# A change to a kernel

A Trainium2 kernel in raw Bass for eight cores. Each change is traced through the code before it is run; then its result is given, and at the end why.

## The inputs

From the reference program:

~~~python
D_MODEL = 1024
BATCH = 8
SEQ = 2048
DEPTH = 1
DEC_BATCH = 128
DEC_SEQ = 1
PAST_LEN = 16384
MIX = D_MODEL
POOL_WIDTH = MIX // 2
POOL_WINDOWS = (2, 4, 8, 16)
POOL_GROUPS = len(POOL_WINDOWS)
POOL_GROUP_W = POOL_WIDTH // POOL_GROUPS
POOL_HIST = max(POOL_WINDOWS) - 1
CONV_CH = MIX - POOL_WIDTH
CONV_K = 31
CONV_HIST = CONV_K - 1
IN_COLS = POOL_WIDTH + 2 * CONV_CH
N_MEM = 256
MEM_HEADS = 4
MEM_HEAD_DIM = D_MODEL // MEM_HEADS
D_FF = -(-8 * D_MODEL // (3 * 256)) * 256
EPS = 1e-6
def setup_inputs(seed: int = 0) -> dict:
    key = jax.random.key(seed)
    ks = jax.random.split(key, 32)
    f32 = jnp.float32
    def nrm(k, shape, scale=1.0):
        return jax.random.normal(k, shape, f32) * scale
    def gain(k, shape):
        return 1.0 + 0.05 * jax.random.normal(k, shape, f32)
    return {
        "x_prompt": nrm(ks[0], (BATCH, SEQ, D_MODEL)),
        "x_sample": nrm(ks[1], (DEC_BATCH, DEC_SEQ, D_MODEL)),
        "mem_prompt": nrm(ks[2], (BATCH, N_MEM, D_MODEL)),
        "state_pool": nrm(ks[3], (DEPTH, DEC_BATCH, POOL_HIST, POOL_WIDTH)),
        "state_conv": nrm(ks[4], (DEPTH, DEC_BATCH, CONV_HIST, CONV_CH), 0.5),
        "cache_mem_k": nrm(ks[5], (DEPTH, DEC_BATCH, N_MEM, MEM_HEADS, MEM_HEAD_DIM)),
        "cache_mem_v": nrm(ks[6], (DEPTH, DEC_BATCH, N_MEM, MEM_HEADS, MEM_HEAD_DIM)),
        "g_mix": gain(ks[7], (DEPTH, D_MODEL)),
        "w_in": nrm(ks[8], (DEPTH, D_MODEL, IN_COLS), D_MODEL ** -0.5),
        "pool_map_w": nrm(ks[9], (DEPTH, POOL_GROUPS, POOL_GROUP_W, POOL_GROUP_W), POOL_GROUP_W ** -0.5),
        "pool_map_b": nrm(ks[10], (DEPTH, POOL_WIDTH), 0.02),
        "pool_scale": gain(ks[11], (DEPTH, POOL_WIDTH)),
        "conv_dw_w": nrm(ks[12], (DEPTH, CONV_K, CONV_CH), CONV_K ** -0.5),
        "conv_dw_b": nrm(ks[13], (DEPTH, CONV_CH), 0.02),
        "conv_ln_g": gain(ks[14], (DEPTH, CONV_CH)),
        "conv_ln_b": nrm(ks[15], (DEPTH, CONV_CH), 0.02),
        "w_out": nrm(ks[16], (DEPTH, MIX, D_MODEL), MIX ** -0.5),
        "g_attn": gain(ks[17], (DEPTH, D_MODEL)),
        "g_mem": gain(ks[18], (DEPTH, D_MODEL)),
        "w_q": nrm(ks[19], (DEPTH, D_MODEL, D_MODEL), D_MODEL ** -0.5),
        "w_k": nrm(ks[20], (DEPTH, D_MODEL, D_MODEL), D_MODEL ** -0.5),
        "w_v": nrm(ks[21], (DEPTH, D_MODEL, D_MODEL), D_MODEL ** -0.5),
        "w_o": nrm(ks[22], (DEPTH, D_MODEL, D_MODEL), D_MODEL ** -0.5),
        "g_ffn": gain(ks[23], (DEPTH, D_MODEL)),
        "w_gate": nrm(ks[24], (DEPTH, D_MODEL, D_FF), D_MODEL ** -0.5),
        "w_up": nrm(ks[25], (DEPTH, D_MODEL, D_FF), D_MODEL ** -0.5),
        "w_down": nrm(ks[26], (DEPTH, D_FF, D_MODEL), D_FF ** -0.5),
        "g_final": gain(ks[27], (D_MODEL,)),
    }
~~~

## The kernel

This version passes the check below. Parts that the changes do not touch are left out, as marked.

~~~python
from contextlib import ExitStack
import numpy as np
import concourse.bass as bass
import concourse.mybir as mybir
from concourse.bass_utils import run_bass_kernel_spmd
F32 = mybir.dt.float32
BF16 = mybir.dt.bfloat16
AF = mybir.ActivationFunctionType
ALU = mybir.AluOpType
AX = mybir.AxisListType
D = 1024
SEQ = 2048
NS = 16
# ... lines 14 to 16 left out
POOL_W = (2, 4, 8, 16)
# ... lines 18 to 21 left out
QT = ((0, 1), (2,), (3,), (4,))
# ... lines 23 to 29 left out
C_GMIX, C_GATT, C_GFFN, C_GMEM, C_GFIN = 0, 8, 16, 24, 32
C_PB, C_PS, C_CB, C_LG, C_LB = 40, 44, 48, 52, 56
C_EPS, C_L16 = 60, 61
# ... lines 33 to 39 left out
STAGE = {e: s for s, es in {
    "sample_sums": ("win_sp", "win_s", "ect", "ect_sum", "cy_s"),
    "softmax_stats": ("mx", "nb", "rc", "mx_s", "nb_s", "rc_s"),
    "norm_rstd": ("lnv", "rstd", "tln", "trs", "s_ln", "s_rstd"),
# ... lines 44 to 56 left out
    def up(self, name, *key, by=1):
        stage = STAGE.get(name, name)
        if stage not in self.sem:
            self.sem[stage] = self.es.enter_context(self.nc.semaphore(stage))
        self.count[stage] = self.count.get(stage, 0) + by
        self.value[(name,) + key] = self.sem[stage], self.count[stage]
        return self.sem[stage], by
    def dma(self, name, *key):
        return self.up(name, *key, by=16)
    def at(self, *key):
        return (None, 1) if self.counting else self.value[key]
# ... lines 68 to 75 left out
    def take(self, freed_by, skip=(), tag=None):
        while self.next in skip:
            self.next = (self.next + 1) % 8
        b = self.next
        self.next = (b + 1) % 8
        old = self.freed_by.get(b)
        self.freed_by[b] = freed_by
        self.of[tag or freed_by] = b
        return b, old
def hcol(t):
    return 16 if t == 4 else TILES[t][0]
def norm_cols(key):
    if key[0] == "mem":
        return 0, NMEM
    if key[0] == "n2":
        return ATT[key[1]], 512
    return TILES[key[1]]
NORMS = ([("n1", 0), ("n1", 1), ("n1", 2), ("n1", 3), ("mem", 0), ("n1", 4)] + [("n2", a) for a in range(4)]
         + [("n3", t) for t in FFN_TILES] + [("n4", t) for t in FFN_TILES])
NORM_BEFORE = {k: NORMS[i - 1] for i, k in enumerate(NORMS) if i}
FFN_STEPS = [(bk, t, j) for bk in range(NBK) for t in FFN_TILES for j in range(BLOCKS[bk][1])]
TILE_STEPS = [(bk, t) for bk in range(NBK) for t in FFN_TILES]
# ... lines 98 to 104 stand in the diff
    return t <= 2
def acc_of(key):
    return 1 if key == ("n4", 0) else 2 if key[0] == "mem" else 0
def acc_before(key):
    before = [k for k in NORMS[:NORMS.index(key)] if acc_of(k) == acc_of(key) and adder(k) != "sums"]
    return before[-1] if before else None
def p_slot(n):
    return n % 2 if n < 4 else (2, 0, 1)[(n - 4) % 3]
P_BEFORE = {n: max([i for i in range(n) if p_slot(i) == p_slot(n)], default=None) for n in range(NU)}
def build_program():
    nc = bass.Bass("TRN2", target_bir_lowering=False)
    def din(name, shape):
        return nc.dram_tensor(name, list(shape), F32, kind="ExternalInput").ap()
    def dout(name, shape):
        return nc.dram_tensor(name, list(shape), F32, kind="ExternalOutput").ap()
    x_d = din("x", [128, 8, NT])
    mem_d = din("mem", [128, 8, NMEM])
    sp_d = din("sp", [128, 4, 15, NS])
    sc_d = din("sc", [128, 4, 30, NS])
    ck_d = din("ck", [NS, 128, 8, NMEM])
    cv_d = din("cv", [NS, 128, 2, D])
    w_in_d = din("w_in", [128, 12, 8, 128])
# ... lines 127 to 143 left out
    with ExitStack() as es:
# ... lines 145 to 152 left out
        X = buf(0, 66048, F32, "p (k t) -> p k t", k=8)
        H = buf(66048, 33024, BF16, "p (k t) -> p k t", k=8)
        con = buf(99072, 1680, F32)
# ... lines 156 to 161 left out
        F = 103168
# ... lines 163 to 169 left out
        diag = buf(F + 79336, 8192, BF16, "p (g k j) -> p g k j", g=16, k=8)
# ... lines 171 to 175 left out
        mnt = H[:, 4:8, 1552:2064].rearrange("p i (j m) -> p i j m", j=2)
# ... lines 177 to 179 left out
        mem = buf(F + 32768, 8192, F32, "p (k m) -> p k m", k=8)
# ... lines 181 to 183 left out
        sq = buf(F + 102400, 4096, F32, "p (i x) -> p i x", i=2)
# ... lines 185 to 218 left out
        epsc = con[:, C_EPS:C_EPS + 1]
        def col(c, n=1):
            return con[:, c:c + n]
# ... lines 222 to 235 left out
        def tensor_program(e, S):
# ... lines 237 to 249 left out
            def norm_sum(key):
                n = norm_cols(key)[1]
                b = bank_for("lnv", *key)
                if adder(key) == "sums":
                    for k in range(8):
                        e.wait_ge(*S.at("sq", *key, k))
                        e.matmul(out=bank(b)[:, 0:n], lhsT=onesf, rhs=sq[:, k % 2, 0:n], start=(k == 0), stop=(k == 7)).then_inc(
                            *S.up("sums", *key, k))
                    return
                e.wait_ge(*S.at(adder(key), *key, 7))
                e.matmul(out=bank(b)[:, 0:n], lhsT=onesf, rhs=acc[acc_of(key)][:, 0:n], start=True, stop=True).then_inc(
                    *S.up("sum", *key))
# ... lines 262 to 269 left out
            def w_in_pair(t, j):
                n, h0 = TILES[t][1], hcol(t)
                rhs = [H[:, k, h0:h0 + n] for k in range(8)]
                if t == 0:
                    e.wait_ge(*S.at("w_in%d" % j))
                b = bank_for("glu", t, j)
                for k in range(8):
                    if j == 0:
                        e.wait_ge(*S.at("h", "n1", t, k))
                    i = e.matmul(out=bank(b)[:, 0:n], lhsT=w_in[:, 2 * j, k, :], rhs=rhs[k], start=(k == 0), stop=(k == 7))
                i.then_inc(*S.up("v_ps", t, j))
                b = bank_for("gr" if late(t) else "sig", t, j)
                group(bank(b)[:, 0:n], [(w_in[:, 2 * j + 1, k, :], rhs[k]) for k in range(8)]).then_inc(*S.up("g_ps", t, j))
# ... lines 283 to 302 left out
            def conv(q, cs=range(4)):
                for c in cs:
                    b = bank_for("cyv", QT[q][-1], c)
                    if q == 0 and c == 0:
                        e.wait_ge(*S.at("diag"))
                    e.wait_ge(*S.at("rc%d" % (c // 2), q, 3))
                    for k in range(8):
                        for h in range(4):
                            i = e.matmul(out=bank(b)[32 * h:32 * h + 32, :], lhsT=diag[:, 4 * c + h, k, :],
# ... lines 312 to 334 left out
            def memory_rows(js, w, name, ready):
                for j in js:
                    if j % 2 == 0 and name == "k":
                        e.wait_ge(*S.at("w_k%d" % (j // 2)))
                    if j == 0:
                        if name == "v":
                            e.wait_ge(*S.at(ready))
                        e.wait_ge(*S.at("h", "mem", 0, 7))
                    b = bank_for(name + "_st", j)
                    group(bank(b)[:, 0:256], [(w(k, j), mnt[:, k // 2, k % 2, :]) for k in range(8)]
# ... lines 345 to 415 left out
                vb = ring[:, (NS + k) % 3, :].rearrange("p (c n) -> p c n", c=2)
                for mc in range(2):
                    for h in range(4):
                        i = e.matmul(out=bank(7)[32 * h:32 * h + 16, 256:512], lhsT=pz[:, 2 * h + mc, 16 * k:16 * k + 16],
                                     rhs=vb[:, mc, h * 256:h * 256 + 256], start=(k == 0 and mc == 0),
                                     stop=(k == NS - 1 and mc == 1), skip_group_check=True)
                i.then_inc(*S.up("kv_used", NS + k))
            def sample_o_turn():
                b = bank_for("oT")
                e.wait_ge(*S.at("o_s"))
                for c in range(2):
                    i = e.transpose(out=bank16(b)[:, c, :], in_=o_s[:, c * 128:c * 128 + 128], identity=idb)
                i.then_inc(*S.up("to_ps"))
            def sample_out():
                b = bank_for("xs")
                e.wait_ge(*S.at("oT"))
                for d in range(8):
                    i = group(small(b)[:, d, :], [(w_o[:, i8, d * 128:(d + 1) * 128],
                                                   oT[:, i8 % 2, 32 * (i8 // 2):32 * (i8 // 2) + 16]) for i8 in range(8)])
                i.then_inc(*S.up("xs_ps"))
            e.wait_ge(*S.at("onesf"))
# ... lines 437 to 462 stand in the diff
            conv(1, (2, 3))
            w_out_part(0, range(8))
            w_out_part(1, range(8))
            ln_sums(2)
            norm_sum(("n1", 4))
            w_in_a(3)
            pool_map(1)
            w_in_pair(4, 0)
            w_in_pair(4, 1)
            conv(2)
            w_in_pair(4, 2)
            w_in_pair(4, 3)
            ln_sums(3)
            w_out_part(2, range(8))
            w_in_a(4)
            pool_map(2)
            b = bank_for("s_rstd")
            e.wait_ge(*S.at("s_acc"))
            e.matmul(out=bank(b)[:, 0:NS], lhsT=onesf, rhs=ss[:, 8, :], start=True, stop=True).then_inc(*S.up("s_sum"))
            conv(3)
            w_out_part(3, range(8))
# ... lines 484 to 496 left out
            for n in range(NU):
# ... lines 498 to 515 left out
                if n == 12:
                    norm_sum(("n3", 2))
# ... lines 518 to 543 left out
            for bk, (j0, nj) in enumerate(BLOCKS):
                for t in FFN_TILES:
                    for j in range(nj):
# ... lines 547 to 549 left out
                        if bk == 0 and t == 2 and j == 2:
                            norm_sum(("n3", 3))
# ... lines 552 to 554 left out
                        if bk == NBK - 1 and j == 0 and t in (4, 1, 0):
                            norm_sum(("n4", FFN_TILES[FFN_TILES.index(t) - 2]))
                        if j == 0 and pending:
                            down(*pending)
                        if bk == 0 and t == 3 and j == 1:
                            norm_sum(("n3", 4))
                        if bk == 0 and t == 4 and j == 0:
                            norm_sum(("n3", 1))
                        if bk == 0:
# ... lines 564 to 576 left out
                            if t == 1 and j == 2:
                                norm_sum(("n3", 0))
# ... lines 579 to 581 left out
            norm_sum(("n4", 1))
            norm_sum(("n4", 0))
        def scalar_program(e, S):
            def squares(key, k0, k1, ready):
                c0, n = norm_cols(key)
                src = mem if key[0] == "mem" else X
                for k in range(k0, k1):
                    if k == 0:
                        for r in ready:
                            e.wait_ge(*S.at(*r))
                    if k >= 2:
                        e.wait_ge(*S.at(adder(key), *key, k - 2 if adder(key) == "sums" else max(k - 2, 1)))
                    elif key in NORM_BEFORE:
                        e.wait_ge(*S.at(adder(NORM_BEFORE[key]), *NORM_BEFORE[key], 7))
                    e.activation(out=sq[:, k % 2, 0:n], in_=src[:, k, c0:c0 + n], func=AF.Square).then_inc(*S.up("sq", *key, k))
            def norm_rstd(key):
                n = norm_cols(key)[1]
                r, s = acc[acc_of(key)][:, 0:n], bank(B_("lnv", *key))[:, 0:n]
                if key[0] == "n1" and late(key[1]):
                    r = late_scale[key[1]]
                    if key[1] == 2:
                        s = s.rearrange("p (i x) -> p i x", i=2)
                if adder(key) == "sums":
                    e.wait_ge(*S.at("sums", *key, 7))
                else:
                    e.wait_ge(*S.at("sum", *key))
                e.activation(out=r, in_=s, func=AF.Ln, scale=1.0 / D, bias=epsc).then_inc(
                    *S.up("lnv", *key))
                e.wait_ge(*S.at("lnv", *key))
                e.activation(out=r, in_=r, func=AF.Exp, scale=-0.5).then_inc(*S.up("rstd", *key))
            def sigmoid(t, j):
                n = TILES[t][1]
                i = GATES.index((t, j))
                if late(t):
                    e.wait_ge(*S.at("gr", t, j))
                    e.activation(out=sg[:, i % 2, 0:n], in_=sg[:, i % 2, 0:n], func=AF.Sigmoid).then_inc(*S.up("sig", t, j))
                else:
                    e.wait_ge(*S.at("g_ps", t, j))
                    e.wait_ge(*S.at("glu", *GATES[i - 2]))
                    e.activation(out=sg[:, i % 2, 0:n], in_=bank(B_("sig", t, j))[:, 0:n], func=AF.Sigmoid).then_inc(
                        *S.up("sig", t, j))
            def a_copies(t):
                c0, n, o = PROMPT[t]
                for j in range(4):
                    e.wait_ge(*S.at("a_ps", t, j))
                    src = bank(B_("a_sb", t, j))
                    if j == 0:
                        e.wait_ge(*S.at("a_halo", Q_OF[t]))
                    e.activation(out=a[:, j, 15 + o:15 + o + n], in_=src[:, c0:c0 + n], func=AF.Copy).then_inc(
                        *S.up("a_sb", t, j))
            def conv_copy(q, cs=range(4)):
                for c in cs:
                    e.wait_ge(*S.at("conv_ps", q, c))
                    src = bank(B_("cyv", QT[q][-1], c))
# ... lines 636 to 638 left out
                    for t in QT[q]:
                        c0, n, o = PROMPT[t]
                        y0 = 264 * (t == 1) + c0
                        e.activation(out=H[:, 4 + c, hcol(t) + c0:hcol(t) + c0 + n], in_=src[:, o:o + n], func=AF.Identity,
                                     bias=col(C_CB + c))
                        e.activation(out=cy[:, c, y0:y0 + n], in_=src[:, o:o + n], func=AF.Identity, bias=col(C_CB + c)).then_inc(
# ... lines 645 to 649 left out
            def ln_squares(t):
                n, y0 = TILES[t][1], 264 * (t == 1)
                for c in range(4):
# ... lines 653 to 657 left out
                    e.activation(out=sqc[:, c, 0:n], in_=cy[:, c, y0:y0 + n], func=AF.Square).then_inc(*S.up("lsq", t, c))
# ... lines 659 to 684 left out
            def token_rstd(at):
                r = rs16[:, 4 * at:4 * at + 4]
                e.wait_ge(*S.at("tsum", at))
                e.activation(out=r, in_=bank(B_("tln", at))[:, 0:4], func=AF.Ln, scale=1.0 / D, bias=epsc).then_inc(
                    *S.up("tln", at))
                e.wait_ge(*S.at("tln", at))
                e.activation(out=r, in_=r, func=AF.Exp, scale=-0.5, bias=col(C_L16)).then_inc(*S.up("trs", at))
            def exps(n):
                e.wait_ge(*S.at("nb", n))
                if P_BEFORE[n] is not None:
                    e.wait_ge(*S.at("t_ps", P_BEFORE[n]))
                if n == 4:
                    e.wait_ge(*S.at("v_ps", 7))
                for h in range(4):
                    e.activation(out=pr[p_slot(n)][:, h * 256:(h + 1) * 256],
                                 in_=bank(B_("ex", n, h // 2 * 2 + 1))[:, (h % 2) * 256:(h % 2) * 256 + 256], func=AF.Exp,
                                 scale=rs16[:, n:n + 1], bias=stat[:, n % 3, 1, h:h + 1],
                                 accum_out=stat[:, n % 3, 2, h:h + 1]).then_inc(*S.up("ex", n, h))
            def turned(n):
                e.wait_ge(*S.at("t_ps", n))
                if n % 4 == 0 and n:
                    e.wait_ge(*S.at("av_ps", n // 4 - 1, 7))
# ... lines 707 to 723 stand in the diff
            squares(("n1", 3), 0, 4, [("x3a",)])
            sigmoid(2, 2)
            e.wait_ge(*S.at("x3b"))
            squares(("n1", 3), 4, 8, [])
            sigmoid(2, 3)
# ... lines 729 to 735 stand in the diff
            sigmoid(3, 0)
            ln_rstd(0)
# ... lines 738 to 743 stand in the diff
            conv_copy(1, (0, 1))
            mapped(0)
            mapped(1)
            conv_copy(1, (2, 3))
            ln_squares(2)
            squares(("n1", 4), 0, 8, [("x4",)])
            ln_rstd(2)
            norm_rstd(("n1", 4))
            a_copies(3)
            ln_silu(2)
            mapped(2)
            sigmoid(4, 0)
            sigmoid(4, 1)
            conv_copy(2)
            ln_squares(3)
            sigmoid(4, 2)
            sigmoid(4, 3)
            e.wait_ge(*S.at("xo", 0, 7))
            e.activation(out=ss[:, 0:8, :], in_=X[:, :, 0:NS], func=AF.Square).then_inc(*S.up("s_sq"))
            ln_rstd(3)
            ln_silu(3)
            a_copies(4)
            mapped(3)
            squares(("n2", 0), 0, 8, [("xo", 2, 7)])
# ... lines 768 to 788 left out
            for n in range(NU):
                exps(n)
                if n == 6:
                    squares(("n2", 3), 0, 8, [("xo", 0, 7), ("xo", 1, 7)])
                if n == 10:
                    squares(("n3", 2), 0, 8, [("xa", 0, 7)])
                if n >= 2:
                    turned(n - 2)
                if n < 3:
                    squares(("n2", 1), 3 * n, min(3 * n + 3, 8), [("xo", 3, 7)])
# ... lines 799 to 806 left out
                if n in (4, 5):
                    squares(("n2", 2), 4 * n - 16, 4 * n - 12, [("xo", 4, 7)])
# ... lines 809 to 812 left out
                if n == 13:
                    norm_rstd(("n3", 2))
# ... lines 815 to 818 left out
            for bk, (j0, nj) in enumerate(BLOCKS):
                for i, t in enumerate(FFN_TILES):
                    n = TILES[t][1]
                    for j in range(nj):
# ... lines 823 to 828 left out
                        if bk == 0:
                            if t == 2 and j == 0:
                                turned(15)
                            if t == 2 and j in (0, 1):
                                squares(("n3", 3), 4 * j, 4 * j + 4, [("xa", 1, 7)])
                            if t == 2 and j == 2:
                                norm_rstd(("n3", 3))
                            if t == 2 and j in (3, 4):
                                squares(("n3", 4), 4 * j - 12, 4 * j - 8, [("xa", 2, 7)])
                            if t == 3 and j == 1:
                                norm_rstd(("n3", 4))
                            if t == 3 and j in (3, 4):
                                squares(("n3", 1), 4 * j - 12, 4 * j - 8, [("xa", 3, 7)])
                            if t == 4 and j == 0:
                                norm_rstd(("n3", 1))
# ... lines 844 to 846 left out
                            if t == 1 and j == 0:
                                squares(("n3", 0), 0, 8, [("xs",)])
                            if t == 1 and j == 2:
                                norm_rstd(("n3", 0))
                        if bk == NBK - 1 and i >= 1 and j >= 1:
                            squares(("n4", FFN_TILES[i - 1]), 2 * j - 2, 2 * j, [("xf", bk, FFN_TILES[i - 1], 7)])
                        if bk == NBK - 1 and i >= 2 and j == 0:
                            norm_rstd(("n4", FFN_TILES[i - 2]))
            squares(("n4", 0), 0, 8, [("xf", NBK - 1, 0, 7)])
            norm_rstd(("n4", 1))
            norm_rstd(("n4", 0))
        def chunk_adds(e, S, key, k1, k2):
            n, name, t = norm_cols(key)[1], adder(key), acc[acc_of(key)]
            for k in range(k1, k2):
                if k == 1:
                    before = acc_before(key)
                    if before:
                        if before[0] == "n2":
                            e.wait_ge(*S.at("tsum", before[1]))
                        elif before[0] == "n1" and late(before[1]):
                            e.wait_ge(*S.at("sum", *before))
                        else:
                            e.wait_ge(*S.at("h", *before, 7))
                else:
                    e.wait_ge(*S.at(name, *key, k - 1))
                e.wait_ge(*S.at("sq", *key, k))
                e.tensor_tensor(out=t[:, 0:n], in0=sq[:, 0, 0:n] if k == 1 else t[:, 0:n], in1=sq[:, k % 2, 0:n],
                                op=ALU.add).then_inc(*S.up(name, *key, k))
        def vector_program(e, S):
            def norm_rows(key, gain, dst, src=None, ks=range(8)):
                c0, n = norm_cols(key)
                src = X if src is None else src
                e.wait_ge(*S.at("rstd", *key))
                for k in ks:
# ... lines 881 to 889 stand in the diff
                        e.wait_ge(*S.at("x2%s" % "ab"[k // 4]))
                    e.tensor_scalar(out=H[:, k, c0:c0 + n], in0=X[:, k, c0:c0 + n], scalar1=col(C_GMIX + k), scalar2=None,
                                    op0=ALU.mult).then_inc(*S.up("h", "n1", t, k))
            def by_scale(t, out, src):
                r = late_scale[t]
                if t == 2:
                    out, src = [v.rearrange("p (i x) -> p i x", i=2) for v in (out, src)]
                return e.tensor_tensor(out=out, in0=src, in1=r, op=ALU.mult)
            def gate(t, j):
                n, i = TILES[t][1], GATES.index((t, j))
                e.wait_ge(*S.at("g_ps", t, j))
                if j == 0:
                    e.wait_ge(*S.at("rstd", "n1", t))
                if i >= 2:
                    e.wait_ge(*S.at("glu", *GATES[i - 2]))
                by_scale(t, sg[:, i % 2, 0:n], bank(B_("gr", t, j))[:, 0:n]).then_inc(*S.up("gr", t, j))
            def a_late(t):
                c0, n, o = PROMPT[t]
                r = late_scale[t]
                for j in range(4):
                    e.wait_ge(*S.at("a_ps", t, j))
                    src = bank(B_("a_dv", t, j))
                    if t == 2 and j == 0:
                        e.wait_ge(*S.at("a_halo", 1))
                    if t == 0:
                        e.tensor_tensor(out=sp[:, j, 15, :], in0=src[:, 0:NS], in1=r[:, 0:NS], op=ALU.mult).then_inc(
                            *S.up("as", j))
                    out = a[:, j, 15 + o:15 + o + n]
                    if t == 2:
                        by_scale(t, out, src).then_inc(*S.up("a_dv", t, j))
                    else:
                        e.tensor_tensor(out=out, in0=src[:, c0:c0 + n], in1=r[:, c0:c0 + n], op=ALU.mult).then_inc(
                            *S.up("a_dv", t, j))
            def h1(t):
# ... lines 924 to 926 left out
                norm_rows(("n1", t), C_GMIX, lambda k: H[:, k, h0:h0 + n])
            def h3(t, ks=range(8)):
# ... lines 929 to 933 left out
                norm_rows(("n3", t), C_GFFN, lambda k: H[:, k, c0:c0 + n], ks=ks)
            def final(t):
                c0, n = TILES[t]
                norm_rows(("n4", t), C_GFIN, lambda k: X[:, k, c0:c0 + n])
            def glu(t, j):
                c0, n, o = PROMPT[t]
                e.wait_ge(*S.at("v_ps", t, j))
                e.wait_ge(*S.at("sig", t, j))
                v = bank(B_("glu", t, j))
                s = sg[:, GATES.index((t, j)) % 2, :]
                if late(t):
                    by_scale(t, s[:, 0:TILES[t][1]], s[:, 0:TILES[t][1]]).then_inc(*S.up("sr", t, j))
                    e.wait_ge(*S.at("sr", t, j))
                if t == 0:
                    if j == 0:
                        e.wait_ge(*S.at("g0"))
                    e.tensor_tensor(out=sc[:, j, 30, :], in0=v[:, 0:NS], in1=s[:, 0:NS], op=ALU.mult).then_inc(
                        *S.up("glu_s", j))
                if t >= 2:
                    e.wait_ge(*S.at("rc%d" % (j // 2), Q_OF[t] - 1, 3))
                    e.tensor_copy(out=G[:, j, 0:30], in_=G[:, j, 512:542]).then_inc(*S.up("g_halo", t, j))
                if t == 4:
                    e.tensor_tensor(out=gl[:, j, :], in0=v[:, 480:512], in1=s[:, 480:512], op=ALU.mult).then_inc(
                        *S.up("gl", j))
                if t >= 2:
                    e.wait_ge(*S.at("g_halo", t, j))
                e.tensor_tensor(out=G[:, j, 30 + o:30 + o + n], in0=v[:, c0:c0 + n], in1=s[:, c0:c0 + n], op=ALU.mult
                                ).then_inc(*S.up("glu", t, j))
# ... lines 962 to 1010 left out
            def h2(at, ready, ks=range(8)):
# ... lines 1012 to 1014 left out
                for k in ks:
# ... lines 1016 to 1034 left out
                e.wait_ge(*S.at("ex", n, 3))
                e.reciprocal(out=stat[:, i, 3, :], in_=stat[:, i, 2, :]).then_inc(*S.up("rc", n))
                e.wait_ge(*S.at("rc", n))
                for h in range(4):
                    p = pr[p_slot(n)][:, h * 256:(h + 1) * 256]
                    e.tensor_scalar(out=p, in0=p, scalar1=stat[:, i, 3, h:h + 1], scalar2=None, op0=ALU.mult).then_inc(
                        *S.up("prob", n, h))
            def sample_softmax():
                e.wait_ge(*S.at("kv_used", NS - 1))
                e.tensor_reduce(out=st_s[:, 0:1], in_=bank(7)[:, 0:256], axis=AX.X, op=ALU.max).then_inc(*S.up("mx_s"))
                e.wait_ge(*S.at("mx_s"))
                e.tensor_scalar(out=st_s[:, 1:2], in0=st_s[:, 0:1], scalar1=-0.0625, scalar2=None, op0=ALU.mult).then_inc(
                    *S.up("nb_s"))
                e.wait_ge(*S.at("ex_s"))
                e.reciprocal(out=st_s[:, 3:4], in_=st_s[:, 2:3]).then_inc(*S.up("rc_s"))
                e.wait_ge(*S.at("rc_s"))
                e.tensor_scalar(out=p_s, in0=p_s, scalar1=st_s[:, 3:4], scalar2=None, op0=ALU.mult).then_inc(*S.up("p_s"))
            e.wait_ge(*S.at("con"))
            e.tensor_tensor(out=diag.rearrange("p g k j -> p (g k) j"),
                            in0=col(C_WS, 128).unsqueeze(2).to_broadcast([128, 128, 32]),
                            in1=col(C_MASK, 32).unsqueeze(1).to_broadcast([128, 128, 32]), op=ALU.mult).then_inc(*S.up("diag"))
            e.tensor_tensor(out=pbs, in0=col(C_PB, 4), in1=col(C_PS, 4), op=ALU.mult).then_inc(*S.up("pbs"))
# ... lines 1057 to 1071 stand in the diff
            chunk_adds(e, S, ("n1", 3), 4, 8)
# ... lines 1073 to 1082 stand in the diff
            ln_stats(1)
            ln_centre(1)
            glu(3, 1)
            ln_scale(0)
# ... lines 1087 to 1092 stand in the diff
            out_adds(0, range(4, 8))
            chunk_adds(e, S, ("n1", 4), 4, 8)
            out_adds(1, range(8))
            ln_stats(2)
            ln_centre(2)
            ln_scale(2)
            h1(4)
            glu(4, 0)
            glu(4, 1)
            glu(4, 2)
            glu(4, 3)
            out_adds(2, range(4))
            ln_stats(3)
            ln_centre(3)
            ln_scale(3)
            out_adds(2, range(4, 8))
            e.wait_ge(*S.at("s_sq"))
            e.tensor_reduce(out=ss[:, 8, :], in_=ss[:, 0:8, :].rearrange("p k b -> p b k"), axis=AX.X, op=ALU.add).then_inc(
                *S.up("s_acc"))
            chunk_adds(e, S, ("n2", 0), 1, 8)
            out_adds(3, range(8))
            ln_stats(4)
# ... lines 1115 to 1157 left out
            for i_step, (bk, t, j) in enumerate(FFN_STEPS):
# ... lines 1159 to 1168 left out
                if bk == 0 and t == 2 and j == 1:
                    chunk_adds(e, S, ("n3", 3), 4, 8)
# ... lines 1171 to 1180 left out
                if bk == NBK - 1 and j >= 1 and t != 2:
                    chunk_adds(e, S, ("n4", FFN_TILES[FFN_TILES.index(t) - 1]), max(2 * j - 2, 1), 2 * j)
                if bk == 0:
                    if t == 2 and j == 0:
                        chunk_adds(e, S, ("n3", 3), 1, 4)
                    if t == 2 and j == 3:
                        h3(3)
                    if t == 2 and j in (3, 4):
                        chunk_adds(e, S, ("n3", 4), max(4 * j - 12, 1), 4 * j - 8)
                    if t == 3 and j == 2:
                        h3(4)
                    if t == 3 and j in (3, 4):
                        chunk_adds(e, S, ("n3", 1), max(4 * j - 12, 1), 4 * j - 8)
# ... lines 1194 to 1202 left out
                    if t == 1 and j == 0:
                        chunk_adds(e, S, ("n3", 0), 1, 8)
# ... lines 1205 to 1209 left out
            chunk_adds(e, S, ("n4", 0), 1, 8)
            final(1)
            final(0)
        def gpsimd_program(e, S):
            def pooled(q, g):
                h0 = 16 if q == 0 else hcol(QT[q][0])
                w, src, x = POOL_W[g], pt[:, WIN_AT[g], :], a[:, g, :]
# ... lines 1217 to 1220 left out
                if q == 0:
                    o = 31
                    e.tensor_tensor(out=src[:, 15:31], in0=src[:, 15:31], in1=col(C_IC + 16 * g, 16), op=ALU.mult).then_inc(
                        *S.up("head", g))
                e.tensor_scalar(out=src[:, o:527], in0=src[:, o:527], scalar1=1.0 / w, scalar2=None, op0=ALU.mult).then_inc(
# ... lines 1226 to 1229 left out
                e.tensor_tensor(out=H[:, g, h0:h0 + 512], in0=src[:, 15:527], in1=x[:, 15:527], op=ALU.subtract).then_inc(
# ... lines 1231 to 1240 left out
            def windows(q, gs=range(4)):
                for g in gs:
# ... lines 1243 to 1252 left out
                    src, sh, i = a[:, g, :], 1, (0, 1, 1, 0)[g]
                    while sh < w:
# ... lines 1255 to 1262 left out
                        e.tensor_tensor(out=dst[:, lo:527], in0=src[:, lo:527], in1=src[:, lo - sh:527 - sh], op=ALU.add
                                        ).then_inc(*(S.up("win", q, g) if last else S.up("win_part", q, g, sh)))
                        src, i, sh = dst, 1 - i, 2 * sh
# ... lines 1266 to 1295 left out
                            e.wait_ge(*S.at("ect_sum", c, m))
                        e.tensor_tensor(out=ect[:, 0:m - k, :], in0=ect[:, 0:m - k, :], in1=ect[:, k:m, :], op=ALU.add).then_inc(
                            *S.up("ect_sum", c, k))
                        m = k
                    e.wait_ge(*S.at("ect_sum", c, 1))
                    e.tensor_scalar(out=cys[:, c, :], in0=ect[:, 0, :], scalar1=col(C_CS + c), scalar2=None, op0=ALU.add
                                    ).then_inc(*S.up("cy_s", c))
            def adds(key, k1, k2):
                chunk_adds(e, S, key, k1, k2)
            def load_kv(i):
                if i >= 3:
                    e.wait_ge(*S.at("kv_used", i - 3))
                src = ck_d[i] if i < NS else cv_d[i - NS]
                e.dma_start(out=ring[:, i % 3, :], in_=src.rearrange("p c n -> p (c n)")).then_inc(*S.dma("kv%d" % (i % 3), i))
            def load_j(bk, j):
                if bk >= 2:
                    e.wait_ge(*S.at("d_ps", bk - 2, 0, 7))
                e.dma_start(out=wj[bk % 2][j], in_=w_f_d[BLOCKS[bk][0] + j]).then_inc(*S.dma("wj%d%d" % (bk % 2, j), bk))
            def load_w_in(i):
                e.dma_start(out=w_in[:, 2 * i:2 * i + 2], in_=w_in_d[:, 2 * i:2 * i + 2]).then_inc(*S.dma("w_in%d" % i))
            load_w_in(0)
            e.memset(onesf, 1.0).then_inc(*S.up("onesf"))
# ... lines 1318 to 1331 stand in the diff
            e.wait_ge(*S.at("w_in5"))
            e.dma_start(out=wmap, in_=wmap_d).then_inc(*S.dma("wmap"))
            e.dma_start(out=idb, in_=id_d).then_inc(*S.dma("idb"))
            e.dma_start(out=w_out[:, 0:4], in_=w_out_d[:, 0:4]).then_inc(*S.dma("w_out0"))
            sample_windows()
            pooled_sample()
            e.wait_ge(*S.at("h", "mem", 0, 7))
            e.dma_start(out=w_out[:, 4:8], in_=w_out_d[:, 4:8]).then_inc(*S.dma("w_out1"))
            windows(0)
            a_halo(1)
            windows(1)
            a_halo(2)
            windows(2)
            for i in range(4):
                e.wait_ge(*S.at("g_ps", 4, i))
                e.dma_start(out=w_k[:, 2 * i:2 * i + 2], in_=w_k_d[:, 2 * i:2 * i + 2]).then_inc(*S.dma("w_k%d" % i))
            a_halo(3)
            windows(3, (0, 1))
            e.wait_ge(*S.at("conv_ps", 3, 3))
            e.dma_start(out=w_qt, in_=w_qt_d).then_inc(*S.dma("w_qt"))
            windows(3, (2, 3))
            e.wait_ge(*S.at("k_ps", 7))
# ... lines 1354 to 1404 left out
            load_j(1, 4)
            load_j(1, 5)
            for bk in (2, 3):
                for j in range(BLOCKS[bk][1]):
                    load_j(bk, j)
        def sync_program(e, S):
            def load_x(t):
                c0, n = TILES[t]
                e.dma_start(out=X[:, :, c0:c0 + n], in_=x_d[:, :, c0:c0 + n]).then_inc(*S.dma("x%d" % t))
            def load_x_halves(t):
                c0, n = TILES[t]
                for i in range(2):
                    e.dma_start(out=X[:, 4 * i:4 * i + 4, c0:c0 + n], in_=x_d[:, 4 * i:4 * i + 4, c0:c0 + n]).then_inc(
                        *S.dma("x%d%s" % (t, "ab"[i])))
            def shifted(q):
                for c in (0, 2):
                    for t in QT[q]:
                        e.wait_ge(*S.at("glu", t, c + 1))
                    if q:
                        e.wait_ge(*S.at("conv_ps", q - 1, c + 1))
                    for s in range(4):
                        e.dma_start(out=R[32 * s:32 * s + 32, c // 2], in_=G[:, c:c + 2, s:s + 540]).then_inc(
# ... lines 1427 to 1437 stand in the diff
            e.wait_ge(*S.at("w_in5"))
            e.dma_start(out=mem, in_=mem_d).then_inc(*S.dma("mem"))
            e.dma_start(out=sp[:, :, 0:15, :], in_=sp_d).then_inc(*S.dma("sp"))
            e.wait_ge(*S.at("cy_s", 3))
            for i in range(4):
                e.dma_start(out=cyp[32 * i:32 * i + 32], in_=cys[i:128:4]).then_inc(*S.dma("cyp"))
            e.dma_start(out=cs_d, in_=sc[:, :, 1:31, :]).then_inc(*S.dma("cs"))
            e.wait_ge(*S.at("sp"))
            e.wait_ge(*S.at("as", 3))
            e.dma_start(out=ps_d, in_=sp[:, :, 1:16, :]).then_inc(*S.dma("ps"))
            shifted(1)
            e.wait_ge(*S.at("pooled_s", 3))
            e.wait_ge(*S.at("a_dv", 2, 3))
            e.wait_ge(*S.at("ps"))
            e.wait_ge(*S.at("cs"))
            load_x(4)
            shifted(2)
            shifted(3)
            e.wait_ge(*S.at("a_sb", 4, 3))
            e.dma_start(out=pp_d, in_=a[:, :, 512:527]).then_inc(*S.dma("pp"))
            e.wait_ge(*S.at("gl", 3))
# ... lines 1459 to 1497 left out
def _consts():
# ... lines 1499 to 1502 left out
    c[:, C_EPS] = EPS
# ... lines 1504 to 1506 left out
def _prep(x_prompt, x_sample, mem_prompt, state_pool, state_conv, cache_mem_k, cache_mem_v,
# ... lines 1508 to 1510 left out
    con = _consts()
    def fm(v, n):
        return f(v).reshape(n, 128).T
    con[:, C_GMIX:C_GMIX + 8] = fm(g_mix[0], 8)
    con[:, C_GATT:C_GATT + 8] = fm(g_attn[0], 8)
    con[:, C_GFFN:C_GFFN + 8] = fm(g_ffn[0], 8)
    con[:, C_GMEM:C_GMEM + 8] = fm(g_mem[0], 8)
    con[:, C_GFIN:C_GFIN + 8] = fm(g_final, 8)
    con[:, C_PB:C_PB + 4] = fm(pool_map_b[0], 4)
    con[:, C_PS:C_PS + 4] = fm(pool_scale[0], 4)
    con[:, C_CB:C_CB + 4] = fm(conv_dw_b[0], 4)[CONV_ORDER]
    con[:, C_LG:C_LG + 4] = fm(conv_ln_g[0], 4)[CONV_ORDER]
    con[:, C_LB:C_LB + 4] = fm(conv_ln_b[0], 4)[CONV_ORDER]
    con[:, C_CS:C_CS + 4] = fm(conv_dw_b[0], 4)
    cw = f(conv_dw_w[0])
    for c in range(4):
        con[:, C_CW + c * CONV_K:C_CW + (c + 1) * CONV_K] = cw[:, c * 128:(c + 1) * 128].T
    taps = np.concatenate([cw, np.zeros((1, 512), np.float32)], 0).reshape(8, 4, 4, 32, 4)
    con[:, C_WS:C_WS + 128] = taps.transpose(1, 3, 2, 4, 0).reshape(128, 128)
# ... lines 1530 to 1536 left out
    shared = {
# ... lines 1538 to 1540 left out
        "consts": con, "ident": np.eye(128, dtype=np.float32),
    }
    in_maps = []
    for c in (range(NCORES) if cores is None else cores):
# ... lines 1545 to 1547 left out
        m["mem"] = _rows(f(mem_prompt[c]).T)
# ... lines 1549 to 1577 left out
~~~

## The check

Each version is built for the chip and then run in the instruction-level simulator with its race detector on. The run must end, and the outputs must be finite and agree with the reference within bounds. A version can fail by a data race, a semaphore race, a deadlock, NaN or inf, wrong values, a read of memory that it has not written, or a refusal by the build. The simulator fills memory that was never written with NaN and refuses most reads of bytes that still belong to an earlier tile.

## Change 1, to the kernel above

~~~diff
--- before.py
+++ after.py
@@ -98,7 +98,7 @@
 GATES = [(0, 0), (0, 1), (1, 0), (1, 1), (0, 2), (1, 2), (0, 3), (1, 3)] + [(t, j) for t in (2, 3, 4) for j in range(4)]
 WIN_AT = (0, 0, 1, 1)
 def adder(key):
-    if key in (("n1", 0), ("n1", 1)):
+    if key == ("n1", 0):
         return "sums"
     return "addg" if key == ("mem", 0) or key == ("n3", 2) or key[0] == "n2" and key[1] else "addv"
 def late(t):
@@ -437,26 +437,27 @@
             norm_sum(("n1", 0))
             w_in_pair(0, 0)
             w_in_pair(0, 1)
+            w_in_pair(1, 0)
             norm_sum(("n1", 1))
-            w_in_pair(1, 0)
             w_in_pair(1, 1)
             for j in (2, 3):
                 w_in_pair(0, j)
                 w_in_pair(1, j)
-            for j in range(4):
-                w_in_pair(2, j)
-                if j == 2:
-                    norm_sum(("n1", 2))
+            w_in_pair(2, 0)
+            w_in_pair(2, 1)
             w_in_a(0)
+            norm_sum(("n1", 2))
             w_in_a(1)
+            w_in_pair(2, 2)
+            w_in_pair(2, 3)
             norm_sum(("n1", 3))
             conv(0)
-            norm_sum(("mem", 0))
             for j in range(4):
                 w_in_pair(3, j)
                 if j == 1:
                     ln_sums(0)
                     ln_sums(1)
+                    norm_sum(("mem", 0))
             w_in_a(2)
             conv(1, (0, 1))
             pool_map(0)
@@ -707,17 +708,24 @@
                 u = n % 4
                 e.activation(out=pT[:, :, 128 * u:128 * u + 128], in_=bank16(B_("pT", n)), func=AF.Copy).then_inc(*S.up("pT", n))
             e.wait_ge(*S.at("con"))
+            e.activation(out=sq[:, 0, 0:1], in_=con[:, C_EPS:C_EPS + 1], func=AF.Square).then_inc(*S.up("table"))
+            e.wait_ge(*S.at("table"))
             squares(("n1", 0), 0, 8, [("x0",)])
             norm_rstd(("n1", 0))
-            squares(("n1", 1), 0, 8, [("x1",)])
+            squares(("n1", 1), 0, 4, [("x1",)])
             sigmoid(0, 0)
+            squares(("n1", 1), 4, 8, [])
+            sigmoid(0, 1)
             norm_rstd(("n1", 1))
-            sigmoid(0, 1)
-            for i in range(2, 8):
-                sigmoid(*GATES[i])
+            sigmoid(1, 0)
+            sigmoid(1, 1)
+            sigmoid(0, 2)
+            sigmoid(1, 2)
             squares(("n1", 2), 0, 4, [("x2a",)])
+            sigmoid(0, 3)
             e.wait_ge(*S.at("x2b"))
             squares(("n1", 2), 4, 8, [])
+            sigmoid(1, 3)
             norm_rstd(("n1", 2))
             sigmoid(2, 0)
             sigmoid(2, 1)
@@ -729,7 +737,6 @@
             norm_rstd(("n1", 3))
             squares(("mem", 0), 0, 8, [("mem",)])
             conv_copy(0)
-            norm_rstd(("mem", 0))
             conv_sample()
             ln_squares(0)
             ln_squares(1)
@@ -738,6 +745,7 @@
             ln_rstd(1)
             sigmoid(3, 1)
             ln_silu(0)
+            norm_rstd(("mem", 0))
             sigmoid(3, 2)
             ln_silu(1)
             sigmoid(3, 3)
@@ -881,9 +889,9 @@
                     e.scalar_tensor_tensor(out=dst(k), in0=src[:, k, c0:c0 + n], scalar=col(gain + k),
                                            in1=acc[acc_of(key)][:, 0:n], op0=ALU.mult, op1=ALU.mult).then_inc(
                         *S.up("h", *key, k))
-            def h_late(t):
+            def h_late(t, ks=range(8)):
                 c0, n = TILES[t]
-                for k in range(8):
+                for k in ks:
                     if t < 2 and k == 0:
                         e.wait_ge(*S.at("x%d" % t))
                     if t == 2 and k % 4 == 0:
@@ -1057,15 +1065,32 @@
             h_late(0)
             h_late(1)
             gate(0, 0)
-            for i in range(1, 8):
-                gate(*GATES[i])
-                glu(*GATES[i - 1])
+            chunk_adds(e, S, ("n1", 1), 1, 4)
+            gate(0, 1)
+            glu(0, 0)
+            chunk_adds(e, S, ("n1", 1), 4, 8)
+            glu(0, 1)
+            gate(1, 0)
+            gate(1, 1)
+            glu(1, 0)
+            gate(0, 2)
+            glu(1, 1)
+            gate(1, 2)
+            glu(0, 2)
+            h_late(2, range(4))
+            chunk_adds(e, S, ("n1", 2), 1, 4)
+            gate(0, 3)
+            glu(1, 2)
+            h_late(2, range(4, 8))
+            chunk_adds(e, S, ("n1", 2), 4, 8)
+            gate(1, 3)
+            glu(0, 3)
             glu(1, 3)
-            h_late(2)
-            chunk_adds(e, S, ("n1", 2), 1, 8)
+            a_late(0)
             gate(2, 0)
             gate(2, 1)
             glu(2, 0)
+            a_late(1)
             chunk_adds(e, S, ("n1", 3), 1, 4)
             gate(2, 2)
             glu(2, 1)
@@ -1073,10 +1098,7 @@
             gate(2, 3)
             glu(2, 2)
             glu(2, 3)
-            a_late(0)
-            a_late(1)
             h1(3)
-            norm_rows(("mem", 0), C_GMEM, lambda k: mnt[:, k // 2, k % 2, :], src=mem)
             glu(3, 0)
             ln_stats(0)
             ln_centre(0)
@@ -1087,6 +1109,7 @@
             glu(3, 2)
             ln_scale(1)
             glu(3, 3)
+            norm_rows(("mem", 0), C_GMEM, lambda k: mnt[:, k // 2, k % 2, :], src=mem)
             a_late(2)
             out_adds(0, range(4))
             chunk_adds(e, S, ("n1", 4), 1, 4)
@@ -1318,14 +1341,15 @@
             e.memset(G, 0.0).then_inc(*S.up("g0"))
             e.memset(a[:, :, 0:15], 0.0).then_inc(*S.up("a0"))
             e.memset(ones, 1.0).then_inc(*S.up("ones"))
-            e.wait_ge(*S.at("x0"))
+            e.wait_ge(*S.at("diag"))
             load_w_in(1)
             e.wait_ge(*S.at("w_in0"))
             load_w_in(2)
             e.wait_ge(*S.at("w_in1"))
             load_w_in(3)
+            e.wait_ge(*S.at("w_in2"))
+            load_w_in(4)
             e.wait_ge(*S.at("w_in3"))
-            load_w_in(4)
             load_w_in(5)
             sample_conv()
             adds(("mem", 0), 1, 8)
@@ -1427,11 +1451,11 @@
                             *S.dma("rc%d" % (c // 2), q, s))
             e.dma_start(out=con, in_=con_d).then_inc(*S.dma("con"))
             load_x(0)
-            e.wait_ge(*S.at("x0"))
+            e.wait_ge(*S.at("diag"))
             load_x(1)
             e.wait_ge(*S.at("w_in1"))
             load_x_halves(2)
-            e.wait_ge(*S.at("x2b"))
+            e.wait_ge(*S.at("w_in3"))
             e.dma_start(out=sc[:, :, 0:30, :], in_=sc_d).then_inc(*S.dma("sc"))
             load_x_halves(3)
             shifted(0)
~~~

### Trace

1. Hunks in order.
- `adder`: ("n1", 1) moves from "sums" to "addv", so it uses `acc[0]`.
- Tensor program: `norm_sum(("n1", 1))` goes after `w_in_pair(1, 0)`. The tile 2 pairs are split around `w_in_a(0)`, `norm_sum(("n1", 2))`, `w_in_a(1)`. The mem sum moves into the tile 3 loop. PSUM bank order changes.
- Scalar: a "table" activation on `sq[:, 0, 0:1]`; squares and sigmoids interleaved; `norm_rstd(("mem", 0))` later.
- Vector: `h_late` takes `ks`; gates, glus, adds and `a_late` reordered; mem rows later.
- Gpsimd and sync: DMA gating waits change (diag, w_in2, w_in3).

2. `adder`. Does the vector chain for ("n1", 1) collide on `acc[0]`? `acc_before(("n1", 1))` drops ("n1", 0) because its adder is "sums", so add k=1 has no earlier user. `norm_rstd` of ("n1", 0) and ("n1", 1) writes `late_scale`, not `acc`. For ("n1", 2) the predecessor is now ("n1", 1), which is late, so k=1 waits `S.at("sum", *before)`. `norm_sum` increments that on its non-"sums" branch. The accumulator is guarded by that line.

3. `sq` slots for ("n1", 1). k=0 waits `sums` (n1, 0, 7). k=2 and k=3 both wait addv 1, which has read slots 0 and 1. k=4 waits addv 2, and k=7 waits addv 5. For ("n1", 2), k=0 waits addv (n1, 1, 7). Every overwrite follows its read.

4. The "table" activation reads `con` after `S.at("con")`, writes one column of slot 0, and is waited for before k=0. Its operands are SBUF fp32, so this is legal for ScalarE, and the write-after-write is ordered by the wait.

5. Scalar against vector, first trips. Scalar: squares(n1, 1) 0..3, sigmoid(0,0), squares 4..7, sigmoid(0,1), rstd(n1, 1). Vector: gate(0,0), adds 1..3, gate(0,1), glu(0,0), adds 4..7, glu(0,1), gate(1,0).
- Squares k=2 needs add 1, which follows gate(0,0); that needs only g_ps(0,0) and rstd(n1, 0).
- glu(0,0) needs sig(0,0), which needs gr(0,0), already issued.
- gate(1,0) needs rstd(n1, 1), hence the tensor sum after add 7. Add 7 is earlier on the vector queue.
These advance.

6. Middle trips. `GATES` indices are (1,0)=2, (1,1)=3, (0,2)=4, (1,2)=5, (0,3)=6, (1,3)=7.
- gate(0,2) waits glu(1,0), just before it. gate(1,2) waits glu(1,1), also before it.
- Squares(n1, 2) 2 and 3 need add 1, which follows glu(0,2); that needs sig(0,2), earlier on scalar.
- gate(0,3) comes after adds 1..3, and sigmoid(0,3) after squares 3. gate(1,3) comes after adds 4..7, and sigmoid(1,3) after squares 7.
No cycle between the two engines here.

7. Banks. `take` is a plain round robin over 8, and each new holder gets `old = self.freed_by.get(b)`. The body of `bank_for` is left out; it is the caller that gets `old`. Counting from a relative bank 0:
- lnv(n1,0) 0; pair(0,0) 1,2; pair(0,1) 3,4; pair(1,0) 5,6; lnv(n1,1) 7.
- pair(1,1) 0,1, old lnv(n1,0) and glu(0,0).
- pair(0,2) 2,3; pair(1,2) 4,5, old gr(0,1) and glu(1,0).
- pair(0,3) 6,7; pair(1,3) 0,1, old glu(1,1) and gr(1,1).
- pair(2,0) 2,3, old glu(0,2) and gr(0,2); pair(2,1) 4,5.
All these owners run on the vector or scalar queue ahead of the point where the new bank is needed.

8. Next, `w_in_a(0)`. Its body is left out, but `a_late` reads `src = bank(B_("a_dv", t, j))` for j = 0..3. Each read uses the same columns (`src[:, 0:NS]`, `c0:c0 + n`) and its own tag, and waits its own `a_ps`. That gives four banks: 6, 7, 0, 1, with old owners glu(0,3), gr(0,3), glu(1,3), gr(1,3). The vector program reaches all four before `a_late(0)`, so this much proceeds.

9. Then `norm_sum(("n1", 2))`: `b = bank_for("lnv", *key)`. Takes since glu(2,0): glu(2,0), gr(2,0), glu(2,1), gr(2,1), four a banks. That is eight, so the ninth returns to bank 2, whose old owner is ("glu", 2, 0). Can glu(2,0) run before this sum?
- Vector order is `a_late(0)`, `gate(2, 0)`, `gate(2, 1)`, `glu(2, 0)`.
- `gate(2, 0)` has `if j == 0: e.wait_ge(*S.at("rstd", "n1", t))`, that is rstd(n1, 2).
- `norm_rstd(("n1", 2))` waits `S.at("sum", *key)`, which only this matmul increments.
- The matmul's bank waits glu(2,0), and glu(2,0) waits sig(2,0), which waits gr(2,0) from that gate.
The ring is closed: sum → rstd → gate(2,0) → sigmoid(2,0) → glu(2,0) → bank → sum.

10. Does the result depend on the starting bank or a skipped one? The distance counts takes only, so the start is irrelevant. If one bank were skipped, the lnv bank would be that of gr(2,0), which the same gate frees: again a ring, though not the same one. In the kernel before the change, `norm_sum(("n1", 2))` stood after pair(2,2), only six takes after glu(2,0), so its bank was owned by glu(1,3), independent of rstd(n1, 2). The move past `w_in_a(0)` is what makes it eight.

11. Remaining places.
- load_w_in(4) now waits w_in2 and load 5 waits w_in3; each waits an earlier DMA on that queue, so no cycle. The `diag` waits depend on `con`, which sync issues first.
- Mem: squares still wait addv(n1, 3, 7), and `norm_rows` still waits rstd(mem). Later reuse of the `mem` bytes is in lines left out.
- In `h_late` with ks 0..3 then 4..7, `k % 4 == 0` still waits x2a and x2b.

12. Weighing. Steps 2 to 6 and 11 close. The ring of step 9 is met on every schedule, since all its parts are program order and fixed semaphore counts. The reservation is that `bank_for` and `w_in_a` are left out; the printed `take` and the readers in `a_late` support one bank per j and a wait on `old`. Forecast: tensor stops at the bank wait for the ("n1", 2) sum, vector at `gate(2, 0)`, scalar at `norm_rstd(("n1", 2))`, and the run deadlocks.

Verdict before the run: it deadlocks (chance of passing: 8 in 100).

### Result

The version deadlocked.

~~~text
DeadlockException: Deadlock detected!
simulate(): machine quiescent with 5 timeline(s) still parked — deadlock:
  Core 0: ACT waits for PE, PE waits for DVE, DVE waits for ACT.
  Core 0: ACT is stuck at I-6367 (EventSemaphore, just before kernel.py:609): sum (Sem103) is 1 and must be >= 2. PE I-307 (Matmult, kernel.py:260) would add 1, but comes 2 instructions after I-305, where PE is stuck; 13 more instructions would add to it.
  Core 0: PE is stuck at I-305 (EventSemaphore, just before kernel.py:260): glu (Sem150) is 8 and must be >= 9. DVE I-7708 (TensorTensor, kernel.py:968) would add 1, but comes 13 instructions after I-7695, where DVE is stuck; 11 more instructions would add to it.
  Core 0: DVE is stuck at I-7695 (EventSemaphore, just before kernel.py:905): norm_rstd (Sem123) is 4 and must be >= 6. ACT I-6368 (Activation, kernel.py:609) would add 1, but comes 1 instruction after I-6367, where ACT is stuck; 37 more instructions would add to it.
  Core 0: PL is stuck at I-9574 (EventSemaphore, just before kernel.py:881): sq (Sem122) is 24 and must be >= 34. ACT I-6377 (Activation, kernel.py:597) would add 1, but comes 10 instructions after I-6367, where ACT is stuck; 135 more instructions would add to it.
  Core 0: SP is stuck at I-10081 (EventSemaphore, just before kernel.py:1450): glu (Sem150) is 8 and must be >= 10. DVE I-7708 (TensorTensor, kernel.py:968) would add 1, but comes 13 instructions after I-7695, where DVE is stuck; 11 more instructions would add to it.
~~~

## Trying a fix

Step 9 found this ring: PE lacks glu 9 (I-305), DVE lacks norm_rstd 6 (I-7695), ACT lacks sum 2 (I-6367). The sum must precede `w_in_a(0)`; `a_late(0)` then needs `glu(2, 0)` first. Likewise, `w_in_a(1)` reuses the bank of `glu(2, 1)`, wrongly behind `a_late(1)`.

~~~diff
--- before.py
+++ after.py
@@ -446,6 +446,6 @@
             w_in_pair(2, 0)
             w_in_pair(2, 1)
+            norm_sum(("n1", 2))
             w_in_a(0)
-            norm_sum(("n1", 2))
             w_in_a(1)
             w_in_pair(2, 2)
@@ -1087,12 +1087,12 @@
             glu(0, 3)
             glu(1, 3)
-            a_late(0)
             gate(2, 0)
             gate(2, 1)
             glu(2, 0)
+            a_late(0)
+            glu(2, 1)
             a_late(1)
             chunk_adds(e, S, ("n1", 3), 1, 4)
             gate(2, 2)
-            glu(2, 1)
             chunk_adds(e, S, ("n1", 3), 4, 8)
             gate(2, 3)
~~~

Assuming four banks per `w_in_a`, the sum takes the bank of glu(0,3). The banks for `w_in_a(0)` end with glu(2,0)'s, and those for `w_in_a(1)` are gr(2,0)'s, glu(2,1)'s, gr(2,1)'s and the sum's; each is freed before its reader's turn. `glu(2, 1)` needs only sigmoid(2,1), already reached on scalar. Later takes reuse banks of work already queued. The main risk is a left-out alias, such as `mem` or `sp`, now used at another time. Chance of passing: 71 in 100.

The patched version passed the check.

The run confirms that the reordered program ends with right values, though not each hunk alone; the patched version was not run on a chip. It cures the ring but gives up `a_late(0)` ahead of `gate(2, 0)`. The sum before `w_in_pair(2, 0)` might keep that, untested. Four banks per `w_in_a` was a guess at left-out lines. "Must precede" is too strong: fewer takes would serve. "Needs only" omits `e.wait_ge(*S.at("v_ps", t, j))` and, for `t >= 2`, the wait on `rc`.

## Why change 1 failed

`take` hands out eight PSUM banks in turn, apart from skipped ones. The reader of the bank's last holder, eight takes back when none is skipped, must therefore not wait for the result of the new take or of later TensorE work. After the change that reader was `glu(2, 0)`, which waits through `gate(2, 0)` for the sum's own result. Before the change the sum stood after `w_in_pair(2, 2)`, on the bank of glu (1, 3), and both `a_late` calls came after `glu(2, 3)`. A chip would hang too: the Trainium skill's page on debugging hangs names unsatisfiable semaphore waits as a cause.

The trace in hindsight. The forecast was right. Step 9 decided it. The counts hold on recount: from the take for glu (2, 0) on, that one included, eight takes come ahead of the sum, and in the earlier order six. Steps 7 to 9 rested on left-out lines, the bodies of `bank_for` and `w_in_a`; PE waiting for the ninth glu bears out the wait on the old holder and agrees with four banks per `w_in_a`. The parked places named in step 12 are confirmed for PE, DVE and ACT. The trace did not carry the count on to `w_in_a(1)`: by the same count its second bank waits for `glu(2, 1)`, which stood behind `a_late(1)`, a second ring that no run showed. The patched version orders both.

To carry over. When matmul groups are reordered over round-robin PSUM banks, recount the takes to each moved group and to the groups after it, and find each bank's last holder; do the same when only readers are moved. Then check that the holder's reader does not wait, through any engine's program order, for the result of that group or of a later one on the same engine. Carry the count on past the first ring found.
